# A change to a kernel

A Trainium2 kernel in raw Bass. Each change is traced through the code before it is run; then its result is given, and at the end why.

## The inputs

From the reference program:

~~~python
D_MODEL = 1024
BATCH = 1
SEQ = 512
DEPTH = 2
DEC_BATCH = 8
DEC_SEQ = 8
PAST_LEN = 4096
PAGE_SIZE = 128
D_MIX = D_MODEL
D_HALF = D_MIX // 2
LRU_HEADS = 8
LRU_HEAD_DIM = D_HALF // LRU_HEADS
LRU_CONV = 4
RG_C = 8.0
SC_CONV = 3
FFN_CONV = 3
D_FF = 2816
N_IN = 5 * D_HALF
EPS = 1e-6
kernel_name = "hybrid_rglru_shortconv_convffn_step"
_drawn_inputs = setup_inputs
def setup_inputs(seed: int = 0) -> dict:
    key = jax.random.key(seed)
    ks = iter(jax.random.split(key, 40))
    nrm = lambda shape, s: jax.random.normal(next(ks), shape, jnp.float32) * s
    d = {}
    d["x_prompt"] = nrm((BATCH, SEQ, D_MODEL), 1.0)
    d["x_sample"] = nrm((DEC_BATCH, DEC_SEQ, D_MODEL), 1.0)
    d["c_prompt"] = nrm((BATCH, D_MODEL), 1.0)
    d["c_sample"] = nrm((DEC_BATCH, D_MODEL), 1.0)
    d["state_lru_h"] = nrm((DEPTH, DEC_BATCH, D_HALF), 0.5)
    d["state_lru_conv"] = nrm((DEPTH, DEC_BATCH, LRU_CONV - 1, D_HALF), 0.5)
    d["state_sc_conv"] = nrm((DEPTH, DEC_BATCH, SC_CONV - 1, D_HALF), 0.5)
    d["state_ffn_conv"] = nrm((DEPTH, DEC_BATCH, FFN_CONV - 1, D_FF), 0.5)
    d["w_ada"] = nrm((DEPTH, D_MODEL, 6 * D_MODEL), 0.5 * D_MODEL ** -0.5)
    d["b_ada"] = nrm((DEPTH, 6 * D_MODEL), 0.01)
    d["norm1_g"] = 1.0 + nrm((DEPTH, D_MODEL), 0.01)
    d["norm2_g"] = 1.0 + nrm((DEPTH, D_MODEL), 0.01)
    d["w_in"] = nrm((DEPTH, D_MODEL, N_IN), D_MODEL ** -0.5)
    d["lru_conv_w"] = nrm((DEPTH, LRU_CONV, D_HALF), LRU_CONV ** -0.5)
    d["lru_conv_b"] = nrm((DEPTH, D_HALF), 0.01)
    d["lru_wa"] = nrm((DEPTH, LRU_HEADS, LRU_HEAD_DIM, LRU_HEAD_DIM), LRU_HEAD_DIM ** -0.5)
    d["lru_ba"] = nrm((DEPTH, D_HALF), 0.01)
    d["lru_wx"] = nrm((DEPTH, LRU_HEADS, LRU_HEAD_DIM, LRU_HEAD_DIM), LRU_HEAD_DIM ** -0.5)
    d["lru_bx"] = nrm((DEPTH, D_HALF), 0.01)
    u = jax.random.uniform(next(ks), (DEPTH, D_HALF), jnp.float32, 0.9, 0.999)
    a0 = u ** (1.0 / RG_C)
    d["lru_lambda"] = jnp.log(a0) - jnp.log1p(-a0)
    d["sc_conv_w"] = nrm((DEPTH, SC_CONV, D_HALF), SC_CONV ** -0.5)
    d["w_out"] = nrm((DEPTH, D_MIX, D_MODEL), D_MIX ** -0.5)
    d["ffn_w_up"] = nrm((DEPTH, D_MODEL, 2 * D_FF), D_MODEL ** -0.5)
    d["ffn_conv_w"] = nrm((DEPTH, FFN_CONV, D_FF), FFN_CONV ** -0.5)
    d["ffn_w_down"] = nrm((DEPTH, D_FF, D_MODEL), D_FF ** -0.5)
    d["final_g"] = 1.0 + nrm((D_MODEL,), 0.01)
    return d
def setup_inputs(seed=0):
    import zlib
    import numpy as np
    out = dict(_drawn_inputs(seed))
    spreads = {}
    factors = {'norm1_g': 3.772,
     'norm2_g': 26.719,
     'lru_ba': 43.319,
     'lru_bx': 30.467,
     'final_g': 31.062,
     'lru_conv_b': 4.554}
    for name, (base, spread) in spreads.items():
        noise = np.random.default_rng([zlib.crc32(name.encode()), seed]).standard_normal(out[name].shape)
        drawn = base * np.exp(spread * noise) if base else spread * noise
        out[name] = __import__('jax').numpy.asarray(drawn.astype(out[name].dtype))
    for name, factor in factors.items():
        out[name] = (out[name] * factor).astype(out[name].dtype)
    return out
~~~

## The kernel

This version passes the check below. Parts that the changes do not touch are left out, as marked.

~~~python
import math
from contextlib import ExitStack
import concourse.bass as bass
from concourse import mybir
F32 = mybir.dt.float32
F32R = mybir.dt.float32r
ALU = mybir.AluOpType
ACT = mybir.ActivationFunctionType
P = 128
EPS = 1e-6
RG_C = 8.0
def hybrid_trunk_kernel(nc, a, o):
    L, D = a["w_ada"].shape[:2]
    SEQ = a["x_prompt"].shape[1]
    NB, TS = a["x_sample"].shape[:2]
# ... lines 16 to 18 left out
    KX, KH, KF = D // P, DH // P, DFF // P
    HALF = (SEQ + NB * TS) // 2
    HP, HB = SEQ // 2, NB // 2
    HS = HALF - HP
# ... lines 23 to 25 left out
    PADW = SB0 + NB * SW
    NJ = 1 + NB
# ... lines 28 to 31 left out
    V_FW, V_SH, V_SLC, V_SSC, V_SF, V_SP, V_NSP, VN = 108, 174, 206, 302, 366, 718, 722, 726
    VT = [(0, 108, 4, 0), (1, 98, 4, 108), (2, 96, 4, 206), (3, 64, 4, 302),
# ... lines 34 to 42 left out
    TL, PL = 96, 48
    MOD_SH1, MOD_G1, MOD_SH2, MOD_SC2, MOD_G2 = 0, 16, 24, 32, 40
    MOD_SC1 = 8
    with ExitStack() as ctx:
# ... lines 47 to 53 left out
        def sem(name):
            return ctx.enter_context(nc.semaphore(name))
# ... lines 56 to 68 left out
        VEC = sb("vec", [P, L, VN])
        CUR = sb("vec_now", [P, VN])
        MOD = sb("mod", [P, 6 * KX, NJ])
        GS = sb("gain", [P, KX, NJ])
# ... lines 73 to 75 left out
        IDN = sb("ident", [P, P])
# ... lines 77 to 83 left out
        XTMP = sb("x_tmp", [P, 2, NST_])
        SEL = sb("fold", [P, NJ])
        WORK = sb("work", [P, 15 * PADW])
        def wk(i):
            return WORK[:, i * PADW:(i + 1) * PADW]
        CIN = [wk(0), wk(1)]
        XC = [wk(2 + c) for c in range(KH)]
        Z = [wk(6 + c) for c in range(KH)]
        TR, TI, TT = wk(10), wk(11), wk(12)
        HID = [wk(13), wk(14)]
        UC, GE = [wk(2), wk(3)], [wk(4), wk(5)]
        ACC = wk(2)[:, 0:TOK]
        SQ = [wk(11)[:, 0:TOK], wk(12)[:, 0:TOK]]
        RS0 = wk(2)[:, 0:TOK]
        SS = SMALL[:, 128:134]
        NHF = NH[:].rearrange("p k h n -> p (k h n)")
# ... lines 100 to 106 stand in the diff
        XROW = WORK[:, 0:6 * D].rearrange("p (a n) -> p a n", a=6)
        VROW = WORK[:, 6 * D:6 * D + 15 * P].rearrange("p (a n) -> p a n", a=15)
        X_ORDER = [0, 1, 4, 2, 3, 5]
        def vrow(l, i):
            return i if l else (13 if i == 0 else 6 + i)
        YROW = [RAW[:, i // 2].rearrange("p k n -> p (k n)")[:, (i % 2) * D:(i % 2 + 1) * D] for i in range(4)] \
            + [AW[:, 0:D], AW[:, D:2 * D]]
        PS = ctx.enter_context(nc.psum_tensor("ps", [P, 8, 512], F32))
        B_R, B_I, B_MISC, B_ADA = 4, 5, 6, 7
        B_GATE = [B_R, B_I]
        def block_of(q):
            return slice(q * HD, (q + 1) * HD)
        def halves(t):
            return t[:, 0:TOK].rearrange("p (h n) -> p h n", h=2)
        def pr(t3):
            return t3[:, :, 0:HP]
# ... lines 123 to 126 left out
        def spad(t):
            return t[:, SB0:PADW].rearrange("p (b n) -> p b n", b=NB)
        def sp4(t):
            return t[:, SB0:PADW].rearrange("p (h b n) -> p h b n", h=2, b=HB)[:, :, :, PADS:SW]
# ... lines 131 to 134 left out
        def token_tiles():
            return [(i, i // 2, (i % 2) * P, P) if i < 4 else (i, i - 4, HP, HS) for i in range(6)]
        def half_tiles(h):
            return [(t0, w, 3 * h + t0 // P) for _, hh, t0, w in token_tiles() if hh == h]
        def turned(i):
            return PS[:, 2 * (i % 3):2 * (i % 3) + 2, :].rearrange("p b (q n) -> p (b q) n", n=P)
        def scaled_rows(m):
            return T1_HEAD if m == 1 else T1
        def stat_bank(m, h):
            return PS[:, 2 if m == 2 * L + 1 and h else B_R + h, 400:406]
        def acc_of(h):
            return halves(ACC)[:, h]
        def k_pair(t, p, h):
            return t[:, 2 * p:2 * p + 2, h, :]
        def pair_and_half(m, j):
            return (j // 2, j % 2) if m == 1 else (j % 4, j // 4)
        Y_ORDER = [0, 1, 4, 2, 3, 5]
        Y_BANK = [6, 4, 6, 0, 4, 6]
        tile_done = sem("tile_done")
        half_done, norm_p = sem("half_done"), sem("norm_p")
        half_free = [sem("half_free0"), sem("half_free1")]
# ... lines 156 to 162 stand in the diff
        blk_full, gate_done, gate_read, xc_ready = sem("blk_full"), sem("gate_done"), sem("gate_read"), sem("xc_ready")
        lru_act, m2_ready, scan_ready = sem("lru_act"), sem("m2_ready"), sem("scan_ready")
        conv_out, gelu_out = sem("conv_out"), sem("gelu_out")
        lru_prod, prod_hi, mid_ready = sem("lru_prod"), sem("prod_hi"), sem("mid_ready")
        norm_f, norm_hi, norm_ready = sem("norm_f"), sem("norm_hi_ready"), sem("norm_ready")
        x_ready, sq_ready, acc_ready = sem("x_ready"), sem("sq_ready"), sem("acc_ready")
        stat_done, std_ready, diag_ready, rs_done = sem("stat_done"), sem("std_ready"), sem("diag_ready"), sem("rs_done")
        ns_ready, ns_rows, ns_out, ns_stored = sem("ns_ready"), sem("ns_rows"), sem("ns_out"), sem("ns_stored")
        dve_step, act_step, pool_step = sem("dve_step"), sem("act_step"), sem("pool_step")
        c_in, ident_ready = sem("c_in"), sem("ident_ready")
        x_in = [sem(f"x_in{i}") for i in range(6)]
        c_cols, c_sig, c_ready, v_cols, v_ready = sem("c_cols"), sem("c_sig"), sem("c_ready"), sem("v_cols"), sem("v_ready")
        x_cols, lam_e = sem("x_cols"), sem("lam_e")
        x_moved = sem("x_moved")
        fg_in, y_cols, y_rows, y_out = sem("fg_in"), sem("y_cols"), sem("y_rows"), sem("y_out")
        first_full = [sem(f"first_full{b}") for b in range(4)]
        first_used, first_rows, first_cols, first_mod = sem("first_used"), sem("first_rows"), sem("first_cols"), sem("first_mod")
        head_hi, head_lo, rs_copied, lam_ready = sem("head_hi"), sem("head_lo"), sem("rs_copied"), sem("lam_ready")
        v_first, v_in = sem("v_first"), [sem(f"v_in{l}") for l in range(L)]
        t1_ready, ns_read = sem("t1_ready"), sem("ns_read")
        NVEC, NFIRST = 16, 9
# ... lines 184 to 187 left out
            return l * TL + t + 5
        def read(l, t):
            return l * (TL // 2) + t // 2 + 2
        def vectors(engine, l, part, landed):
            def rows(name):
                return a[name][l].rearrange("(k p) -> k p", p=P)
            fs = a["state_ffn_conv"][l].rearrange("b k (c p) -> (b k c) p", p=P)
            for i, r, src in (
                    (0, V_BADA, rows("b_ada")), (0, V_N1, rows("norm1_g")), (0, V_N2, rows("norm2_g")),
                    (0, V_CW, a["lru_conv_w"][l].rearrange("k (c p) -> (k c) p", p=P)),
                    (0, V_CB, rows("lru_conv_b")), (0, V_BA, rows("lru_ba")), (0, V_BX, rows("lru_bx")),
                    (0, V_LAM, rows("lru_lambda")),
                    (0, V_SW, a["sc_conv_w"][l].rearrange("k (c p) -> (k c) p", p=P)),
                    (1, 0, a["ffn_conv_w"][l].rearrange("k (c p) -> (k c) p", p=P)),
                    (1, V_SH - V_FW, a["state_lru_h"][l].rearrange("b (c p) -> (b c) p", p=P)),
                    (2, 0, a["state_lru_conv"][l].rearrange("b k (c p) -> (b k c) p", p=P)),
# ... lines 204 to 219 stand in the diff
                sp.dma_start(RAW[:, s, 0:src.shape[1], :], src).then_inc(raw_full[s], 16)
            def first_block(b):
                if b >= 2:
                    sp.wait_ge(first_used, b - 1)
                ada0 = a["w_ada"][0].rearrange("(k p) c -> p k c", p=P)
                for j in range(2):
                    c0 = j * D + 256 * b
                    sp.dma_start(FIRST[b % 2][:, :, j, :], ada0[:, :, c0:c0 + 256]).then_inc(first_full[b], 16)
            def load_rows(part, s):
                src = a["w_in"][0, :, 256 * s:256 * s + 256].rearrange("(k p) c -> p k c", p=P)
                k = slice(0, KX // 2) if part == 0 else slice(KX // 2, KX)
                sp.dma_start(RAW[:, s, k, :], src[:, k, :]).then_inc(raw_full[s] if part else raw_rows[s], 16)
            first_block(0)
            load_rows(0, 0)
            load_rows(0, 1)
# ... lines 235 to 239 left out
            vectors(sp, 0, slice(NFIRST, None), v_in[0])
            for l in range(L):
# ... lines 242 to 251 left out
                for g, K in enumerate(GROUPS):
                    f0 = sum(GROUPS[:g])
                    with sp.Fori(0, K // 2) as q:
# ... lines 255 to 265 left out
            sp.wait_ge(lo_done, L * PL + 2)
            sp.dma_start(FGB, a["final_g"].rearrange("(u n) -> u n", u=1).broadcast_to([P, D])).then_inc(fg_in, 16)
            ys = o["y_sample"].rearrange("b t n -> (b t) n")
            for j, y in enumerate(Y_ORDER):
                i, h, t0, w = token_tiles()[y]
                sp.wait_ge(y_rows, j + 1)
                dst = o["y_prompt"][0, i * P:(i + 1) * P, :] if i < 4 else ys[h * HS:(h + 1) * HS, :]
                sp.dma_start(dst, YROW[i][0:w, :]).then_inc(y_out, 16)
            sp.wait_ge(y_out, 16 * 6)
        @block.gpsimd
        def _(pool):
            pool.sem_inc(ns_stored, 1)
            nc.gpsimd.memset(IDN[:], 0.0).then_inc(pool_step, 1)
            pool.wait_ge(pool_step, 1)
            nc.gpsimd.affine_select(out=IDN[:], in_=IDN[:], compare_op=ALU.not_equal, fill=1.0, base=0,
                                    pattern=[[-1, P]], channel_multiplier=1).then_inc(ident_ready, 1)
# ... lines 282 to 287 stand in the diff
                pool.wait_ge(ada_slices, n + 1)
                pool.dma_start(AW[:], a["w_ada"].rearrange("l (k p) c -> (l k) p c", p=P)
                               [bass.ds(chunk, 1), :, r * 2048:(r + 1) * 2048]
                               .rearrange("o p c -> p (o c)")).then_inc(ada_w_full, 16)
            pool.wait_ge(pool_step, 2)
            pool.wait_ge(first_full[3], 32)
            for l in range(1, L):
                vectors(pool, l, slice(None), v_in[l])
            for l in range(L):
                pool.wait_ge(gate_done, l * 8 + 1)
                for m, w in enumerate(("lru_wa", "lru_wx")):
                    for q in range(2):
                        src = a[w][l:l + 1].rearrange("o (c q) i j -> q i (o c) j", q=2)[q]
                        pool.dma_start(BLK[q * HD:(q + 1) * HD, m, :, q * HD:(q + 1) * HD], src).then_inc(blk_full, 16)
                for i, (lr, r) in enumerate(ada_rounds(l)):
                    with pool.Fori(0, KX) as k:
# ... lines 304 to 313 left out
        def _(pe):
            T = nc.tensor
# ... lines 316 to 320 left out
            def chunk(i, s, k, xh, xl, start, stop):
                r, c = i // 2, (i % 2) * P
                for h in range(2):
                    out = PS[:, 2 * s + h, 0:HALF]
                    T.matmul(out, WH[:, r, k, c:c + P], xh[:, k, h, :], start=start, stop=False)
                    T.matmul(out, WH[:, r, k, c:c + P], xl[:, k, h, :], start=False, stop=False)
                    last = T.matmul(out, WL[:, r, k, c:c + P], xh[:, k, h, :], start=False, stop=stop)
# ... lines 328 to 337 left out
            def half_chunk(i, s, k, h, xh, xl):
                r, c, out = i // 2, (i % 2) * P, PS[:, 2 * s + h, 0:HALF]
                T.matmul(out, WH[:, r, k, c:c + P], xh[:, k, h, :], start=(k == 0), stop=False)
                T.matmul(out, WH[:, r, k, c:c + P], xl[:, k, h, :], start=False, stop=False)
                return T.matmul(out, WL[:, r, k, c:c + P], xh[:, k, h, :], start=False, stop=(k == KX - 1))
# ... lines 343 to 377 left out
            def ada_slice(n, k):
                pe.wait_ge(ada_w_full, (n - KX) * 16 + 16)
                for g in range(4):
                    last = T.matmul(PS[32 * g:32 * g + 32, B_ADA, :], CT[:, k, :], AW[:, g * 512:(g + 1) * 512],
                                    start=(k == 0), stop=(k == KX - 1))
                last.then_inc(ada_slices, 1)
            def first_product(b):
# ... lines 385 to 387 left out
                for r in range(2):
                    for g in range(4):
                        last = T.matmul(PS[32 * g:32 * g + 32, B_ADA, :], CT[:, 4 * r + g, :],
# ... lines 391 to 393 left out
            def first_turn(b):
# ... lines 395 to 397 left out
                for q in range(4):
                    last = T.matmul(PS[:, B_MISC, 16 * q:16 * q + NJ], ADS[:, q * P:(q + 1) * P], SEL[:], start=True, stop=True)
                last.then_inc(first_cols, 1)
            def ada_turn(m):
                pe.wait_ge(ada_rows_ready, m)
                for q in range(4):
                    last = T.transpose(PS[:, B_MISC, q * P:(q + 1) * P], ADS[:, q * P:(q + 1) * P], IDN[:])
                last.then_inc(ada_cols_done, 1)
            def norm_stats(m, h):
                pe.wait_ge(acc_ready, m * 2 + (h - 1))
                for t0, w, c in half_tiles(h):
                    last = T.matmul(stat_bank(m, h)[0:w, c:c + 1], acc_of(h)[:, t0:t0 + w], AVG[:, 0:1],
                                    start=True, stop=True)
                last.then_inc(stat_done, 1)
            def norm_mean(m, h):
                pe.wait_ge(acc_ready, m * 2 + (h - 1))
                T.matmul(PS[:, B_R + h, 0:HALF], AVG[:], acc_of(h), start=True, stop=True).then_inc(stat_done, 1)
            def norm_spread(m, h):
                pe.wait_ge(diag_ready, h + 1)
                for t0, w, c in half_tiles(h):
                    last = T.matmul(PS[:, B_R + h, t0:t0 + w], ONE[0:w, :], DIAG0[0:w, c, 0:w],
# ... lines 419 to 434 left out
            T.transpose(PS[:, B_MISC, 0:72], VROW[0:72, 14, :], IDN[0:72, 0:72]).then_inc(c_cols, 1)
            def x_tile(j):
                i, h, t0, w = token_tiles()[X_ORDER[j]]
                pe.wait_ge(x_in[i], 16)
                if j >= 3:
                    pe.wait_ge(x_moved, j - 2)
                for k in range(KX):
                    last = T.transpose(turned(j)[:, k, 0:w], XROW[0:w, i, k * P:(k + 1) * P], IDN[0:w, 0:w])
                last.then_inc(x_cols, 1)
            def keep_busy(n):
                for _ in range(n):
                    T.matmul(PS[:, B_ADA, 0:P], AVG[:], AVG[:], start=True, stop=True)
            def first_part(k, h, tiles):
                for i in tiles:
                    half_chunk(i, i, k, h, NH, NL)
            keep_busy(6)
# ... lines 451 to 459 stand in the diff
            norm_spread(1, 0)
            pe.wait_ge(rs_copied, 1)
            x_tile(5)
# ... lines 463 to 472 stand in the diff
                first_part(k, 0, (0, 1))
            pe.wait_ge(lo_half, 1)
            for k in range(2):
                first_part(k, 0, (2,))
            first_product(1)
            pe.wait_ge(norm_ready, 2)
            first_part(0, 1, (0, 1, 2))
            first_turn(1)
            first_part(1, 1, (0, 1, 2))
            first_product(2)
            first_three(2, 2)
            first_three(3)
            first_product(3)
            first_three(4, 3)
            first_three(5)
            first_three(6)
            pe.wait_ge(first_mod, 4)
            pe.wait_ge(v_in[0], 16 * (NVEC - NFIRST))
            for i, n, b, c in VT[1:]:
                last = T.transpose(PS[:, b + 2, c:c + n], VROW[0:n, vrow(0, i), :], IDN[0:n, 0:n])
            last.then_inc(v_cols, 1)
            first_three(7)
            pe.wait_ge(v_ready, 3)
# ... lines 496 to 499 left out
            def y_part(j, ks):
                i, h, t0, w = token_tiles()[Y_ORDER[j]]
                for k in ks:
                    last = T.transpose(PS[0:w, Y_BANK[j] + k // 4, (k % 4) * P:(k % 4 + 1) * P], X[:, k, h, t0:t0 + w], IDN[:])
# ... lines 504 to 506 left out
            for l in range(L):
# ... lines 508 to 520 left out
                for t in range(4, T_WOUT + 4):
# ... lines 522 to 532 left out
                    if l == 0 and t == 5:
                        pe.wait_ge(v_in[1], 16 * NVEC)
                        pe.wait_ge(psum_free[0], 3)
                        for i, n, b, c in VT:
                            last = T.transpose(PS[:, b, c:c + n], VROW[0:n, vrow(1, i), :], IDN[0:n, 0:n])
                        last.then_inc(v_cols, 1)
                    if t in (9, 11, 13, 15):
                        c = (t - 9) // 2
                        if l == 0 and t == 9:
                            pe.wait_ge(v_ready, 5)
# ... lines 543 to 549 left out
                        for m in range(2):
                            for q in range(2):
                                rows, out = block_of(q), block_of(q ^ m)
                                T.matmul(PS[out, B_GATE[q], :], BLK[rows, m, c, q * HD:(q + 1) * HD], XC[c][rows, PADS:SB0],
                                         start=True, stop=True)
                        for m in range(2):
                            T.matmul(PS[:, B_MISC, m * NST_:(m + 1) * NST_], BLK[:, m, c, :],
# ... lines 557 to 579 left out
                for g, K in enumerate(GROUPS):
# ... lines 581 to 585 left out
                    with pe.Fori(0, 2 if g < 2 else 1) as q:
                        for i in range(4):
                            tile(l * PL + q * 2 + T_DN[g] // 2, i, MH, ML, range(K),
                                 (mid_ready, l * 30 + made) if i == 0 else None)
                            if g == 2 and i == 1:
# ... lines 591 to 593 left out
                                for j, (c0, n) in enumerate(NST):
                                    last = T.transpose(PS[0:n, B_MISC if j < 4 else B_R, (j % 4) * P:(j % 4 + 1) * P],
                                                       NS[:, c0:c0 + n], IDN[:])
# ... lines 597 to 611 left out
                if (h, i, k) == (1, 2, KX - 1):
                    pe.wait_ge(y_rows, 1)
                    y_tile(2)
            half_tiles_of_last_four((L - 1) * PL + T_DN[2] // 2 + 2, L * 2 + 1, after_last)
            pe.wait_ge(psum_free[0], read(L - 1, T_DN[2] + KX - 2))
            pe.wait_ge(x_ready, L * 24 - 1)
            y_part(3, range(KX - 1))
            pe.wait_ge(y_rows, 2)
            y_part(4, range(KX - 1))
            norm_stats(L * 2 + 1, 1)
            for j in (3, 4):
                y_part(j, [KX - 1]).then_inc(y_cols, 1)
            pe.wait_ge(y_rows, 3)
            y_tile(5)
        @block.scalar
        def _(act):
# ... lines 628 to 634 stand in the diff
                act.wait_ge(tile_done, l * TL + q * 4 + (2 * n + 2))
                A(WH[:, s], RAW[:, s], ACT.Copy).then_inc(hi_done, 1)
            def split_halves(l, n, part):
                s = n % 2
                if part == 0:
                    act.wait_ge(raw_full[s], l * (8 * PL) + 16 * (n // 2 + 1))
                    act.wait_ge(tile_done, l * TL + (2 * n + 2))
                    A(WH[:, s, 0:KX // 2], RAW[:, s, 0:KX // 2], ACT.Copy).then_inc(hi_half, 1)
                else:
                    A(WH[:, s, KX // 2:KX], RAW[:, s, KX // 2:KX], ACT.Copy).then_inc(hi_done, 1)
            def first_row(b):
                act.wait_ge(first_used, b + 1)
                if b:
                    act.wait_ge(first_cols, b)
                A(ADS[:], PS[:, B_ADA, :], ACT.Copy).then_inc(first_rows, 1)
            def ada_rows(m):
                act.wait_ge(ada_slices, m * 8 + 1)
                act.wait_ge(ada_cols_done, m - 1)
                A(ADS[:], PS[:, B_ADA, :], ACT.Copy).then_inc(ada_rows_ready, 1)
            def std(m, h):
                act.wait_ge(stat_done, m * 2 + (h - 1))
                A(STD[:, 3 * h:3 * h + 2], stat_bank(m, h)[:, 3 * h:3 * h + 2], ACT.Sqrt, bias=EPST[:])
                A(STD[0:HS, 3 * h + 2:3 * h + 3], stat_bank(m, h)[0:HS, 3 * h + 2:3 * h + 3], ACT.Sqrt,
                  bias=EPST[0:HS, :]).then_inc(std_ready, 1)
            def root_mean(m, h):
                act.wait_ge(stat_done, m * 2 + (h - 1))
                A(RS[h], PS[:, B_R + h, 0:HALF], ACT.Sqrt, bias=EPST[:]).then_inc(std_ready, 1)
            def square(e, i):
                act.wait_ge(x_ready, e * 12 + (i + 1))
                if i < 4:
                    A(halves(SQ[i % 2]), X[:, i], ACT.Square).then_inc(sq_ready, 1)
                else:
                    h = (i - 4) // 4
                    A(halves(SQ[i % 2])[:, h], X[:, 4 + i % 4, h], ACT.Square).then_inc(sq_ready, 1)
# ... lines 669 to 675 stand in the diff
                    k = 2 * p + e
                    ins = A(f[:, e, 0:HP], t[:, e, 0:HP], ACT.Identity, scale=GS[:, k, 0:1], bias=MOD[:, sh + k, 0:1])
                ins.then_inc(norm_p, 1)
                act.wait_ge(norm_p, n + 1)
                act.wait_ge(norm_f, n + 1)
                A(k_pair(NH, p, h), f, ACT.Copy).then_inc(norm_hi, 1)
            def end_and_norm(l, e, split0, split1, sh, between):
                m = e + 2
                for i in range(4, 8):
                    square(e, i)
                root_mean(m, 0)
                square(e, 8)
                norm_round(m, sh, 0)
                split(*split0)
                square(e, 9)
                norm_round(m, sh, 1)
# ... lines 692 to 702 left out
            A(SMALL[:, 0:72], PS[:, B_MISC, 0:72], ACT.Sigmoid).then_inc(c_sig, 1)
            act.preload_act_table(ACT.Sqrt)
            act.wait_ge(dve_step, 2)
            def token_squares(j):
                i, h, t0, w = token_tiles()[X_ORDER[j]]
                act.wait_ge(x_in[i], 16)
                c = 3 * h + t0 // P
                ins = A(SQX[j][0:w], XROW[0:w, i, :], ACT.Square, accum_out=SS[0:w, c:c + 1])
                if t0 == HP:
                    ins.then_inc(sq_ready, 1)
                    act.wait_ge(sq_ready, h + 1)
                    A(STD[:, 3 * h:3 * h + 2], SS[:, 3 * h:3 * h + 2], ACT.Sqrt, bias=EPST[:], scale=1.0 / D)
                    A(STD[0:HS, c:c + 1], SS[0:HS, c:c + 1], ACT.Sqrt, bias=EPST[0:HS, :], scale=1.0 / D).then_inc(std_ready, 1)
            def spread_row(h):
                act.wait_ge(rs_done, h + 1)
                A(halves(RS0)[:, h], PS[:, B_R + h, 0:HALF], ACT.Copy).then_inc(rs_copied, 1)
            for j in range(5):
# ... lines 720 to 732 stand in the diff
            head_split(1, 0)
            norm_round(1, MOD_SH1, 1)
            for b in range(1, 4):
                first_row(b)
                if b == 2:
                    head_split(0, 1)
                    head_split(1, 1)
                for h in range(2):
                    norm_round(1, MOD_SH1, 2 * b + h)
            act.wait_ge(v_cols, 2)
            A(VEC[:, 0, 108:366], PS[:, B_MISC, 108:366], ACT.Copy).then_inc(v_ready, 1)
            A(VEC[:, 0, 366:718], PS[:, B_ADA, 0:352], ACT.Copy).then_inc(v_ready, 1)
            for l in range(L):
                split(l, 2)
                for c in range(KH):
# ... lines 748 to 750 left out
                    A(pp(CIN[c % 2]), pr(slot(c)), ACT.Copy)
                    A(sp4(CIN[c % 2]), sm(slot(c)), ACT.Copy).then_inc(psum_free[c % 2], 1)
                split(l, 3)
                act.wait_ge(ns_stored, l + 1)
                for c in range(KH):
                    act.wait_ge(tile_done, done(l, T_CS + c))
                    A(pp(Z[c]), pr(slot(c % 2)), ACT.Copy)
                    A(sp4(Z[c]), sm(slot(c % 2)), ACT.Copy).then_inc(psum_free[c % 2], 1)
                    if c == 1:
                        split(l, 4)
                if l == 0:
                    act.wait_ge(v_cols, 3)
                    A(VEC[:, 1, 0:366], PS[:, B_R, 0:366], ACT.Copy).then_inc(v_ready, 1)
                    A(VEC[:, 1, 366:718], PS[:, B_I, 0:352], ACT.Copy).then_inc(v_ready, 1)
                    act.wait_ge(v_ready, 5)
                    for j in range(L):
                        A(SMALL[:, 80 + 4 * j:84 + 4 * j], VEC[:, j, V_LAM:V_LAM + 4], ACT.Abs).then_inc(act_step, 1)
# ... lines 768 to 770 left out
                def gates(c):
# ... lines 772 to 776 left out
                    for m, (row, v) in enumerate(((TR, V_BA), (TI, V_BX))):
# ... lines 778 to 781 left out
                        A(spad(row)[:, :, PADS:SW], PS[:, B_MISC, m * NST_:(m + 1) * NST_].rearrange("p (b t) -> p b t", t=TS),
# ... lines 783 to 789 left out
                def sc_round(c):
                    act.wait_ge(psum_free[c % 2], read(l, T_BS + c))
                    A(MH[:, 4 + c], halves(HID[c % 2]), ACT.Copy).then_inc(prod_hi, 1)
# ... lines 793 to 812 left out
                for c in range(KH):
# ... lines 814 to 821 left out
                    A(MH[:, c], halves(HID[c % 2]), ACT.Copy).then_inc(prod_hi, 1)
# ... lines 823 to 837 left out
                def up_quad(g, q, made, v_slot):
                    if v_slot == 0:
                        split(l, T_UP[g] // 2 + 1, q)
                    for e in range(2):
                        act.wait_ge(tile_done, l * TL + q * 4 + (T_UP[g] + e + 5))
                        A(pp(CIN[e]), pr(slot(e)), ACT.Copy)
                        A(sp4(CIN[e]), sm(slot(e)), ACT.Copy).then_inc(psum_free[e], 1)
# ... lines 845 to 848 left out
                    for e in range(2):
                        act.wait_ge(psum_free[e], l * PL + q * 2 + (T_UP[g] // 2 + 3))
                        A(MH[:, bass.ds(q * 2 + e, 1)].rearrange("p o h n -> p (o h) n"), halves(HID[e]), ACT.Copy)\
                            .then_inc(prod_hi, 1)
                made = 0
                for g, K in enumerate(GROUPS):
# ... lines 855 to 865 left out
                    else:
# ... lines 867 to 872 left out
                        for i, (c0, n) in enumerate(NST):
                            A(NSR[0:n, i, :], PS[0:n, B_MISC if i < 4 else B_R, (i % 4) * P:(i % 4 + 1) * P],
                              ACT.Copy).then_inc(ns_read, 1)
# ... lines 876 to 885 left out
        def _(dve):
# ... lines 887 to 903 left out
            def split_half(m, l, n, part):
                s, k = n % 2, slice(0, KX // 2) if part == 0 else slice(KX // 2, KX)
# ... lines 906 to 908 left out
            def low(dst_lo, src, hi, signal):
                V.tensor_tensor(dst_lo, src, hi.bitcast(F32), ALU.subtract).then_inc(signal, 1)
            def product(row, g2, g4, src, signal):
                V.tensor_tensor(pr(halves(row)), g2, pr(src), ALU.mult)
                V.tensor_tensor(sm(halves(row)), g4, sm(src), ALU.mult).then_inc(signal, 1)
            def modulation(m, c0, bias):
                dve.wait_ge(ada_cols_done, m)
                out = MOD[:, c0:c0 + 16, :].rearrange("p (g q) j -> p g q j", g=4)
                src = PS[:, B_MISC, :].rearrange("p (q g j) -> p g q j", q=4, g=4)[:, :, :, 0:NJ]
                b = bias.rearrange("p (g q u) -> p g q u", g=4, u=1).broadcast_to([P, 4, 4, NJ])
                V.tensor_tensor(out, src, b, ALU.add).then_inc(mod_ready, 1)
            def gains(c0, v):
                step(V.tensor_scalar(GS[:], MOD[:, c0:c0 + KX, :], 1.0, None, ALU.add))
                g = CUR[:, v:v + KX].rearrange("p (k u) -> p k u", u=1).broadcast_to([P, KX, NJ])
                step(V.tensor_tensor(GS[:], GS[:], g, ALU.mult))
# ... lines 924 to 935 left out
            def rstd(m, h):
# ... lines 937 to 939 left out
                if m == 1:
                    V.tensor_tensor(DIAG0[:, c:c + 3], IDN[:].rearrange("p (u n) -> p u n", u=1).broadcast_to([P, 3, P]),
                                    RST[:, c:c + 3].rearrange("p (i u) -> p i u", u=1).broadcast_to([P, 3, P]),
                                    ALU.mult).then_inc(diag_ready, 1)
# ... lines 944 to 949 left out
            def scaled(m, j, rs):
                n, (p, h) = m * 8 - 8 + j, pair_and_half(m, j)
                factor = rs[h].rearrange("p (u n) -> p u n", u=1).broadcast_to([P, 2, HALF])
                V.tensor_tensor(halves(scaled_rows(m)[j % 2]), k_pair(X, p, h), factor, ALU.mult).then_inc(t1_ready, 1)
                dve.wait_ge(t1_ready, n + 1)
            def sample_part(m, sh, j):
                p, h = pair_and_half(m, j)
                f, t = sm(halves(HID[j % 2])), sm(halves(scaled_rows(m)[j % 2]))
                step(V.tensor_tensor(f, t, seqs(GS, p, h), ALU.mult))
                V.tensor_tensor(f, f, seqs(MOD[:, sh:sh + KX], p, h), ALU.add).then_inc(norm_f, 1)
            def norm_low(m, j):
                p, h = pair_and_half(m, j)
                dve.wait_ge(norm_hi, m * 8 - 8 + j + 1)
                low(k_pair(NL, p, h), halves(HID[j % 2]), k_pair(NH, p, h), norm_ready)
            def normalise(m, sh, h, fill):
                scaled(m, 4 * h, RS)
                for p in range(5):
                    if p < 4:
                        sample_part(m, sh, 4 * h + p)
                    if p:
                        norm_low(m, 4 * h + p - 1)
# ... lines 971 to 973 left out
            def residual(wait, s, xm, mod, free, signal=None):
                dve.wait_ge(tile_done, wait)
                V.scalar_tensor_tensor(out=pr(xm), in0=pr(slot(s)), scalar=mod(0, 1), in1=pr(xm),
                                       op0=ALU.mult, op1=ALU.add)
                tmp = XTMP[:, s].rearrange("p (h b t) -> p h b t", h=2, t=TS)
                V.tensor_tensor(tmp, sm(slot(s)), perseq(mod(1, NJ)), ALU.mult).then_inc(psum_free[s], 1)
# ... lines 980 to 985 left out
            def half_residual(l, e, t, c, i):
# ... lines 987 to 992 left out
                V.scalar_tensor_tensor(out=x[:, 0:HP], in0=PS[:, 2 * s + h, 0:HP], scalar=MOD[:, c + mm, 0:1], in1=x[:, 0:HP],
                                       op0=ALU.mult, op1=ALU.add)
                tmp = XTMP[:, s].rearrange("p (h b t) -> p h b t", h=2, t=TS)[:, h]
                gate = MOD[:, c + mm, 1 + h * HB:1 + (h + 1) * HB].rearrange("p (b u) -> p b u", u=1).broadcast_to([P, HB, TS])
                ins = V.tensor_tensor(tmp, PS[:, 2 * s + h, HP:HALF].rearrange("p (b t) -> p b t", t=TS), gate, ALU.mult)
# ... lines 998 to 1003 left out
                xs = x[:, HP:HALF].rearrange("p (b t) -> p b t", t=TS)
                V.tensor_tensor(xs, xs, tmp, ALU.add).then_inc(x_ready, 1)
# ... lines 1006 to 1036 left out
            def conv3(out, row, w):
                step(V.tensor_scalar(out[:, PADS:], row[:, PADS:], w(2), None, ALU.mult))
                for k in range(2):
                    ins = V.scalar_tensor_tensor(out=out[:, PADS:], in0=row[:, k + 1:PADW - 2 + k], scalar=w(k),
                                                 in1=out[:, PADS:], op0=ALU.mult, op1=ALU.add)
                    if k == 0:
                        step(ins)
                return ins
            step(V.memset(CT[:], 0.0))
            step(V.memset(STD[:], 1.0))
            dve.wait_ge(c_sig, 1)
            step(V.tensor_tensor(CT[:, :, 0], PS[:, B_MISC, 0:8], SMALL[:, 0:8], ALU.mult))
            V.tensor_tensor(CT[:, :, 1:NJ], PS[:, B_MISC, 8:72].rearrange("p (b k) -> p k b", k=KX),
                            SMALL[:, 8:72].rearrange("p (b k) -> p k b", k=KX), ALU.mult).then_inc(c_ready, 1)
            V.tensor_tensor(SEL[:], IDN[:, 0:NJ], IDN[:, 32:32 + NJ], ALU.add).then_inc(dve_step, 1)
            step.n += 1
            dve.wait_ge(dve_step, step.n)
            for g in (2, 3):
                step(V.tensor_tensor(SEL[:], SEL[:], IDN[:, 32 * g:32 * g + NJ], ALU.add))
            def move_tile(j):
                i, h, t0, w = token_tiles()[X_ORDER[j]]
                dve.wait_ge(x_cols, j + 1)
# ... lines 1059 to 1065 stand in the diff
            rstd(1, 1)
            def head_low(s, part):
                k = slice(0, KX // 2) if part == 0 else slice(KX // 2, KX)
                dve.wait_ge(*((hi_done, s + 1) if part else ((hi_half, 1) if s else (head_hi, 1))))
                V.tensor_tensor(WL[:, s, k], RAW[:, s, k], WH[:, s, k].bitcast(F32), ALU.subtract)\
                    .then_inc(lo_done if part else (lo_half if s else head_lo), 1)
            def first_modulation(b):
                dve.wait_ge(first_cols, b + 1)
                out = MOD[:, 0:2 * KX, :].rearrange("p (s k) j -> p s k j", s=2)[:, :, 2 * b:2 * b + 2, :]
                src = PS[:, B_MISC, 0:64].rearrange("p (s e j) -> p s e j", s=2, e=2)[:, :, :, 0:NJ]
                bias = VEC[:, 0, 0:2 * KX].rearrange("p (s k u) -> p s k u", s=2, u=1)[:, :, 2 * b:2 * b + 2, :]\
                    .broadcast_to([P, 2, 2, NJ])
                V.tensor_tensor(out, src, bias, ALU.add).then_inc(first_mod, 1)
                dve.wait_ge(first_mod, b + 1)
# ... lines 1080 to 1086 stand in the diff
            scaled(1, 0, rs0)
            dve.wait_ge(v_ready, 1)
# ... lines 1089 to 1097 stand in the diff
            norm_low(1, 1)
            for b in range(1, 4):
                first_modulation(b)
                sample_part(1, MOD_SH1, 2 * b)
                if b == 2:
                    head_low(0, 1)
                scaled(1, 2 * b + 1, rs0)
                sample_part(1, MOD_SH1, 2 * b + 1)
                norm_low(1, 2 * b)
                if b == 2:
                    head_low(1, 1)
                if b < 3:
                    scaled(1, 2 * b + 2, rs0)
                norm_low(1, 2 * b + 1)
            dve.wait_ge(v_ready, 3)
            step(V.tensor_copy(CUR[:, 0:V_SP], VEC[:, 0, 0:V_SP]))
# ... lines 1114 to 1117 left out
            def softplus():
# ... lines 1119 to 1125 left out
                step(V.tensor_tensor(Zs, E, Q, ALU.mult))
                step(V.tensor_tensor(Z2, Zs, Zs, ALU.mult))
                step(V.tensor_scalar(Q, Z2, 1.0 / 17, None, ALU.mult))
                for d in (15, 13, 11, 9, 7, 5, 3):
                    step(V.scalar_tensor_tensor(out=Q, in0=Q, scalar=1.0 / d, in1=Z2, op0=ALU.add, op1=ALU.mult))
                step(V.scalar_tensor_tensor(out=Q, in0=Q, scalar=1.0, in1=Zs, op0=ALU.add, op1=ALU.mult))
                for l in range(L):
                    m0, q0 = M0[:, 4 * l:4 * l + 4], Q[:, 4 * l:4 * l + 4]
                    step(V.tensor_scalar(m0, VEC[:, l, V_LAM:V_LAM + 4], -1.0, 0.0, ALU.mult, ALU.max))
                    step(V.scalar_tensor_tensor(out=m0, in0=q0, scalar=2.0, in1=m0, op0=ALU.mult, op1=ALU.add))
                    step(V.tensor_scalar(VEC[:, l, V_SP:V_SP + 4], m0, RG_C, None, ALU.mult))
                    step(V.tensor_scalar(VEC[:, l, V_NSP:V_NSP + 4], m0, -RG_C, None, ALU.mult))
                V.tensor_copy(CUR[:, V_SP:VN], VEC[:, 0, V_SP:VN]).then_inc(lam_ready, 1)
            for l in range(L):
# ... lines 1140 to 1143 left out
                for c in range(KH):
# ... lines 1145 to 1151 left out
                    step(V.tensor_scalar(out, row[:, PADS:], cw[3], CUR[:, V_CB + c:V_CB + c + 1], ALU.mult, ALU.add))
                    for k in range(3):
                        ins = V.scalar_tensor_tensor(out=out, in0=row[:, k:PADW - 3 + k], scalar=cw[k], in1=out,
                                                     op0=ALU.mult, op1=ALU.add)
# ... lines 1156 to 1168 left out
                def c_times_h(c):
# ... lines 1170 to 1172 left out
                    V.tensor_tensor(pp(Z[c]), pp(Z[c]), pr(slot(s)), ALU.mult)
                    V.tensor_tensor(sp4(Z[c]), sp4(Z[c]), sm(slot(s)), ALU.mult).then_inc(psum_free[s], 1)
# ... lines 1175 to 1178 left out
                def lru_m2(c):
                    dve.wait_ge(lru_act, l * 8 + (2 * c + 1))
                    step(V.tensor_tensor(CIN[1][:, PADS:], TR[:, PADS:], TR[:, PADS:], ALU.mult))
                    V.scalar_tensor_tensor(out=TT[:, PADS:], in0=CIN[1][:, PADS:], scalar=1.0, in1=TT[:, PADS:],
                                           op0=ALU.add, op1=ALU.mult).then_inc(m2_ready, 1)
                    step(V.tensor_tensor(TI[:, PADS:], TI[:, PADS:], XC[c][:, PADS:], ALU.mult))
                def lru_scan(c):
                    dve.wait_ge(lru_act, l * 8 + (2 * c + 2))
                    step(V.tensor_tensor(TI[:, PADS:], TI[:, PADS:], TT[:, PADS:], ALU.mult))
# ... lines 1188 to 1191 left out
                    V.tensor_tensor_scan(XC[c][:, PADS:], TR[:, PADS:], TI[:, PADS:], 0.0, ALU.mult, ALU.add)\
# ... lines 1193 to 1261 left out
                if l < L - 1:
                    step(V.tensor_copy(BNEXT[:], VEC[:, l + 1, 0:16]))
# ... lines 1264 to 1290 left out
                for g, K in enumerate(GROUPS):
# ... lines 1292 to 1318 left out
                    else:
# ... lines 1320 to 1322 left out
                        if l < L - 1:
                            step(V.tensor_copy(CUR[:], VEC[:, l + 1, :]))
# ... lines 1325 to 1336 left out
            def y_row(j):
                i, h, t0, w = token_tiles()[Y_ORDER[j]]
                dve.wait_ge(y_cols, j + 1)
                V.scalar_tensor_tensor(out=YROW[i][0:w].rearrange("p (b n) -> p b n", b=2),
                                       in0=PS[0:w, Y_BANK[j]:Y_BANK[j] + 2, :],
                                       scalar=RST[0:w, 3 * h + t0 // P:3 * h + t0 // P + 1],
                                       in1=FGB[0:w].rearrange("p (b n) -> p b n", b=2),
                                       op0=ALU.mult, op1=ALU.mult).then_inc(y_rows, 1)
# ... lines 1345 to 1363 left out
_INS = ["x_prompt", "x_sample", "c_prompt", "c_sample", "state_lru_h", "state_lru_conv", "state_sc_conv",
# ... lines 1365 to 1367 left out
def kernel(**inputs):
# ... lines 1369 to 1376 left out
    L, DB, _, DH = inputs["state_lru_conv"].shape
    DFF = inputs["state_ffn_conv"].shape[3]
    shapes = [inputs["x_prompt"].shape, inputs["x_sample"].shape]
# ... lines 1380 to 1386 left out
~~~

## The check

Each version is built for the chip and then run in the instruction-level simulator with its race detector on. The run must end, and the outputs must be finite and agree with the reference within bounds. A version can fail by a data race, a semaphore race, a deadlock, NaN or inf, wrong values, a read of memory that it has not written, or a refusal by the build. The simulator fills memory that was never written with NaN and refuses most reads of bytes that still belong to an earlier tile.

## Change 1, to the kernel above

~~~diff
--- before.py
+++ after.py
@@ -100,7 +100,7 @@
         SQX = [NHF[:, j * D:(j + 1) * D] for j in range(4)] + [AW[:, 0:D], AW[:, D:2 * D]]
         T1 = [wk(3)[:, 0:TOK], wk(5)[:, 0:TOK]]
         T1_HEAD = [wk(0)[:, 0:TOK], wk(1)[:, 0:TOK]]
-        DIAG0 = WORK[:, 13 * PADW:13 * PADW + 6 * P].rearrange("p (i n) -> p i n", i=6)
+        DIAG0 = WORK[:, 6 * D + 15 * P:6 * D + 21 * P].rearrange("p (i n) -> p i n", i=6)
         RS = [wk(4)[:, 0:HALF], wk(10)[:, 0:HALF]]
         NSR = WORK[:, 7 * PADW:7 * PADW + 6 * P].rearrange("p (i n) -> p i n", i=6)
         FGB = WORK[:, 0:D]
@@ -156,7 +156,7 @@
         hi_half, lo_half = sem("hi_half"), sem("lo_half")
         psum_free = [sem("psum_free0"), sem("psum_free1")]
         raw_full = [sem("raw_full0"), sem("raw_full1")]
-        raw_rows = [sem("raw_rows0"), sem("raw_rows1")]
+        raw_rows, gain_ready = [sem("raw_rows0"), sem("raw_rows1")], sem("gain_ready")
         hi_done, lo_done = sem("hi_done"), sem("lo_done")
         ada_w_full, ada_slices = sem("ada_w_full"), sem("ada_slices")
         ada_rows_ready, ada_cols_done, mod_ready = sem("ada_rows_ready"), sem("ada_cols_done"), sem("mod_ready")
@@ -204,16 +204,18 @@
                     (3, 0, a["state_sc_conv"][l].rearrange("b k (c p) -> (b k c) p", p=P)),
                     (4, 0, fs[0:128]), (5, 0, fs[128:256]), (6, 0, fs[256:352]))[part]:
                 engine.dma_start(VROW[r:r + src.shape[0], vrow(l, i), :], src).then_inc(landed, 16)
+        def x_load(engine, j):
+            i, h, t0, w = token_tiles()[X_ORDER[j]]
+            xs = a["x_sample"].rearrange("b t n -> (b t) n")
+            src = a["x_prompt"][0, i * P:(i + 1) * P, :] if i < 4 else xs[h * HS:(h + 1) * HS, :]
+            engine.dma_start(XROW[0:w, i, :], src).then_inc(x_in[i], 16)
         @block.sync
         def _(sp):
             for r, src in ((0, a["c_prompt"]), (8, a["c_sample"])):
                 src = src.rearrange("b (k p) -> (b k) p", p=P)
                 sp.dma_start(VROW[r:r + src.shape[0], 14, :], src).then_inc(c_in, 16)
-            xs = a["x_sample"].rearrange("b t n -> (b t) n")
-            for y in X_ORDER:
-                i, h, t0, w = token_tiles()[y]
-                src = a["x_prompt"][0, i * P:(i + 1) * P, :] if i < 4 else xs[h * HS:(h + 1) * HS, :]
-                sp.dma_start(XROW[0:w, i, :], src).then_inc(x_in[i], 16)
+            for j in range(2, 6):
+                x_load(sp, j)
             def load(p, s, src):
                 src = src.rearrange("o (k p) c -> p (o k) c", p=P)
                 sp.wait_ge(lo_done, p + 1)
@@ -282,6 +284,7 @@
             nc.gpsimd.memset(ONE[:], 1.0).then_inc(ident_ready, 1)
             nc.gpsimd.memset(AVG[:], 1.0 / D).then_inc(ident_ready, 1)
             nc.gpsimd.memset(EPST[:], EPS).then_inc(ident_ready, 1)
+            vectors(pool, 0, slice(0, NFIRST), v_first)
             nc.gpsimd.memset(BLK[:], 0.0).then_inc(pool_step, 1)
             def ada_load(n, l, r, k):
                 chunk = l * KX + k
@@ -451,9 +454,6 @@
             for j in range(3):
                 x_tile(j)
             pe.wait_ge(c_ready, 1)
-            pe.wait_ge(v_first, 16 * NFIRST)
-            n = VT[0][1]
-            T.transpose(PS[:, B_MISC, 0:n], VROW[0:n, vrow(0, 0), :], IDN[0:n, 0:n]).then_inc(v_cols, 1)
             for j in (3, 4):
                 x_tile(j)
             pe.wait_ge(x_moved, 3)
@@ -463,10 +463,13 @@
             keep_busy(4)
             pe.wait_ge(x_moved, 6)
             norm_spread(1, 1)
+            pe.wait_ge(v_first, 16 * NFIRST)
+            n = VT[0][1]
+            T.transpose(PS[:, B_MISC, 0:n], VROW[0:n, vrow(0, 0), :], IDN[0:n, 0:n]).then_inc(v_cols, 1)
             first_product(0)
             pe.wait_ge(v_ready, 1)
             first_turn(0)
-            keep_busy(16)
+            keep_busy(14)
             pe.wait_ge(norm_ready, 1)
             pe.wait_ge(head_lo, 1)
             for k in range(2):
@@ -628,7 +631,8 @@
             A = nc.scalar.activation
             act.sem_inc(ada_rows_ready, 1)
             act.preload_act_table(ACT.Sigmoid)
-            vectors(act, 0, slice(0, NFIRST), v_first)
+            x_load(act, 0)
+            x_load(act, 1)
             def split(l, n, q=0):
                 s = n % 2
                 act.wait_ge(raw_full[s], l * (8 * PL) + q * 16 + 16 * (n // 2 + 1))
@@ -669,7 +673,9 @@
             def norm_round(m, sh, j):
                 n, (p, h) = m * 8 - 8 + j, pair_and_half(m, j)
                 f, t = (halves(r[j % 2]) for r in (HID, scaled_rows(m)))
-                act.wait_ge(*((norm_f if m == 1 else t1_ready), n + 1))
+                if m == 1:
+                    act.wait_ge(gain_ready, p + 1)
+                act.wait_ge(t1_ready, n + 1)
                 if j >= 2:
                     act.wait_ge(norm_ready, n - 1)
                 for e in range(2):
@@ -720,13 +726,13 @@
                 token_squares(j)
             spread_row(0)
             token_squares(5)
-            act.wait_ge(v_cols, 1)
-            A(VEC[:, 0, 0:108], PS[:, B_MISC, 0:108], ACT.Copy).then_inc(v_ready, 1)
             def head_split(s, part):
                 k = slice(0, KX // 2) if part == 0 else slice(KX // 2, KX)
                 act.wait_ge((raw_full if part else raw_rows)[s], 16)
                 A(WH[:, s, k], RAW[:, s, k], ACT.Copy).then_inc(hi_done if part else (hi_half if s else head_hi), 1)
             spread_row(1)
+            act.wait_ge(v_cols, 1)
+            A(VEC[:, 0, 0:108], PS[:, B_MISC, 0:108], ACT.Copy).then_inc(v_ready, 1)
             first_row(0)
             head_split(0, 0)
             norm_round(1, MOD_SH1, 0)
@@ -1059,7 +1065,6 @@
                 V.tensor_copy(X[:, :, h, t0:t0 + w], turned(j)[:, :, 0:w]).then_inc(x_moved, 1)
             for j in range(3):
                 move_tile(j)
-            dve.wait_ge(v_cols, 1)
             rstd(1, 0)
             for j in range(3, 6):
                 move_tile(j)
@@ -1080,7 +1085,8 @@
                 gain = GS[:, 2 * b:2 * b + 2, :]
                 step(V.tensor_scalar(gain, MOD[:, MOD_SC1 + 2 * b:MOD_SC1 + 2 * b + 2, :], 1.0, None, ALU.add))
                 g = VEC[:, 0, V_N1 + 2 * b:V_N1 + 2 * b + 2].rearrange("p (k u) -> p k u", u=1).broadcast_to([P, 2, NJ])
-                step(V.tensor_tensor(gain, gain, g, ALU.mult))
+                V.tensor_tensor(gain, gain, g, ALU.mult).then_inc(gain_ready, 1)
+                dve.wait_ge(gain_ready, b + 1)
             rs0 = [halves(RS0)[:, h] for h in range(2)]
             dve.wait_ge(x_moved, 6)
             dve.wait_ge(rs_copied, 1)
@@ -1089,9 +1095,9 @@
             first_modulation(0)
             sample_part(1, MOD_SH1, 0)
             head_low(0, 0)
+            norm_low(1, 0)
             dve.wait_ge(rs_copied, 2)
             scaled(1, 1, rs0)
-            norm_low(1, 0)
             sample_part(1, MOD_SH1, 1)
             head_low(1, 0)
             scaled(1, 2, rs0)
~~~

### Trace

1. Hunks in order.
   - `DIAG0` moves inside `WORK`.
   - Semaphore `gain_ready` is added.
   - `x_load` is factored out. SP loads j=2..5 and ACT loads j=0,1, on `x_in`.
   - The nine `v_first` vector loads move from ACT to Pool.
   - PE's `v_first` wait and its transpose into bank 6 move after `norm_spread(1, 1)`. `keep_busy` goes 16→14 (bank 7).
   - `norm_round` for m=1 waits on `gain_ready` and `t1_ready` first instead of `norm_f`.
   - ACT's copy of `VEC[:, 0, 0:108]` moves after `spread_row(1)`.
   - DVE's `v_cols` wait before `rstd(1, 0)` goes.
   - The gain multiply signals `gain_ready`.
   - `norm_low(1, 0)` moves before the `rs_copied` 2 wait and `scaled(1, 1)`.

2. Geometry. SEQ is 512, HALF 288, HP 256 and HS 32. The definitions of SB0 and SW are left out. The three-tap look-back `row[:, k:PADW - 3 + k]` against `row[:, PADS:]` needs PADS=3, so PADW = 515 + 8·11 = 603. `WORK` has 9045 columns. `XROW` is 0..6144 and `VROW` is 6144..8064. Old `DIAG0` was 7839..8607, over VROW slots 13 (7808..7936) and 14. New `DIAG0` is 8064..8832, inside `WORK` and past `VROW`.

3. Does the removed DVE wait `dve.wait_ge(v_cols, 1)` leave an overwrite? It protected slot 13, which `vrow(0, 0)` gives, from `rstd`'s DIAG0 write. `rstd(1, 0)` now writes 8064..8448 and `rstd(1, 1)` writes 8448..8832, with no VROW bytes in either. The next DVE reader of vector data waits `v_ready` 1. The removal is covered by the new address.

4. New DIAG0 overlaps `HID[0]` (7839..8415) and `HID[1]` (8442..9018). Can a HID write precede PE's reads in `norm_spread`? ACT's first HID write is `norm_round(1, MOD_SH1, 0)`, after `spread_row(1)`, which executes `act.wait_ge(rs_done, h + 1)` with value 2. DVE's first is `sample_part(1, MOD_SH1, 0)`, after `dve.wait_ge(v_ready, 1)`. That increment comes from the ACT copy issued after the `rs_done` 2 wait. Both spreads have finished by then.

5. HID[0] also covers slot 13 from column 7839. ACT waits `v_cols` 1 before the VEC copy and writes HID later, so PE's transpose has read slot 13. DVE's sample columns, 8095..8127 and 8383..8415, do not touch VROW.

6. Input loads. `X_ORDER` is [0,1,4,2,3,5]. ACT loads tiles 0 and 1, SP loads 4, 2, 3, 5; each has its own `x_in` and reaches 16 once. `token_squares` and `x_tile` wait on those same semaphores, whichever queue issued the load. T1_HEAD and RS0 reuse XROW bytes only after readers that waited on them.

7. Vectors on Pool. `slice(0, NFIRST)` gives nine DMAs, 48+8+8+16+4+4+4+4+12 = 108 rows, and PE waits 16·9 = 144. Is a shared semaphore ambiguous here? The Trainium skill's DMA page warns that partial counts say nothing about a single DMA, but 144 is the total of all, so it means all have landed. They are plain fp32 copies, which SWDGE handles. Pool waits for nothing new, and `pool_step` counts are unchanged.

8. Bank 6. The c columns there are read by ACT's Sigmoid (`c_sig`) and by DVE up to `c_ready`. PE still waits `c_ready` 1 before tiles 3 and 4, hence before the moved transpose. ACT reads 0:108 after `v_cols` 1, and `pe.wait_ge(v_ready, 1)` still precedes `first_turn(0)`, the next bank-6 write. `first_product(0)` meanwhile uses bank 7. `spread_row(1)` reads bank 5 under `rs_done`. No two engines share a bank here. `first_turn`'s opening lines are left out, but they are not changed, and `keep_busy(14)` keeps its place behind it.

9. Cycle check on the start.
   - ACT squares j=0..2 and gives `std_ready` 1; DVE's `rstd(1, 0)` gives `diag_ready` 1.
   - PE, after tiles 3 and 4 and `x_moved` 3, spreads; ACT's `spread_row(0)` gives `rs_copied` 1.
   - PE issues `x_tile(5)`; DVE moves it (`x_moved` 6). ACT's `token_squares(5)` gives `std_ready` 2 and DVE `diag_ready` 2.
   - PE spreads h=1, transposes vectors and runs `first_product(0)`.
   - ACT does `spread_row(1)`, the VEC copy and `first_row(0)`. PE turns, DVE modulates.
   
   Every wait has a producer that is upstream.

10. Does `norm_round` without the early `norm_f` wait read GS or MOD too soon? Round j uses pair p=j//2 and k=2p+e. `first_modulation(b)` waits `first_mod` b+1 and then writes GS[2b:2b+2], ending in `.then_inc(gain_ready, 1)`. ACT waits `gain_ready` p+1, so both MOD and GS of pair p are complete. The scaled rows come under `t1_ready` n+1: round 0 needs 1, round 3 needs 4, round 7 needs 8, and DVE issues `scaled` 0..7 in order.

11. ACT and DVE now write HID[j%2] at the same time. ACT writes columns 0:HP of each half and DVE writes HP:HALF, which are disjoint. The joint copy into NH still follows `act.wait_ge(norm_p, n + 1)` and `act.wait_ge(norm_f, n + 1)`. For reuse, round 2 waits `norm_ready` 1, round 5 waits 4 and round 7 waits 6, so the low part of round j-2 has finished.

12. Reuse of T1_HEAD by DVE. `scaled(1, 2)` overwrites row 0 after `norm_low(1, 0)` waited `norm_hi` 1, so ACT round 0 is finished with it. `scaled(1, 3)` follows `norm_low(1, 1)`, `scaled(1, 4)` follows `norm_low(1, 2)`, and `scaled(1, 7)` follows `norm_low(1, 5)`. `scaled(1, 1)` writes row 1 for the first time.

13. Does moving `norm_low(1, 0)` form a cycle? It waits `norm_hi` 1. ACT needs `gain_ready` 1, `t1_ready` 1 and `norm_f` 1, all made earlier by DVE. `head_low(0, 0)` needs `head_hi` 1, and ACT's `head_split(0, 0)` comes before its round 0. ACT then runs `head_split(1, 0)` and round 1; the latter needs `t1_ready` 2, which DVE issues next, and `norm_f` 2 from `sample_part(1, MOD_SH1, 1)`. `head_low(1, 0)` needs `hi_half`, already supplied. For b=1, PE's `first_turn(1)` needs `norm_ready` 2, which DVE gives before `first_modulation(1)`.

14. The same-engine read of GS after the gain multiply: `step` is replaced by `.then_inc(gain_ready, 1)` and `dve.wait_ge(gain_ready, b + 1)`, an equal wait. `step.n` drops with its increment, so its relative counts agree; ACT's `dve_step` 2 wait comes from the initial memsets. `gain_ready` has one producer and rises 1..4.

15. Weighing. No ordering gap, cycle, wrong index or illegal operand appears in the printed lines. The riskiest new access is ACT's HID write over the relocated DIAG0, closed by `act.wait_ge(rs_done, h + 1)` in `spread_row(1)`. Next is the earlier GS read, closed by `act.wait_ge(gain_ready, p + 1)`. The forecast is that the version passes.

Verdict before the run: it passes the check (chance of passing: 93 in 100).

### Result

The version passed the check. It also gave the right result on a Trainium2 chip.

## Why change 1 passed

A near version failed with a data race:

~~~text
RaceCondition: Single-core race (core 0)
WRITE(work_78) without proper synchronization with prior op WRITE(work_78) that updates v_first to 16, but this WRITE only waited on v_first >= 0. The prior op is SDMA packets on SWDGE queue 0 (qPoolDynamic) engines 0,1,2,3,4,5,6,7,8,9,10,11,12,13,14,15 (#0 on engine 0).
Prior Instruction I-395 :  PL DMACopy out=[dt.float32@work_78_set+7808:[[9045, 48], [1, 128]]] in=[dt.float32@in_b_ada_set:[[128, 48], [1, 128]]] queue=qPoolDynamic mode=Copy oob_is_err=True cce_op=AluOpType.bypass single_packet=False ant_dge_precooked=False  update:S[v_first]+=16
[cut]
~~~

From that version to this one:

~~~diff
--- before.py
+++ after.py
@@ -101,5 +101,5 @@
         T1 = [wk(3)[:, 0:TOK], wk(5)[:, 0:TOK]]
         T1_HEAD = [wk(0)[:, 0:TOK], wk(1)[:, 0:TOK]]
-        DIAG0 = WORK[:, 13 * PADW:13 * PADW + 6 * P].rearrange("p (i n) -> p i n", i=6)
+        DIAG0 = WORK[:, 6 * D + 15 * P:6 * D + 21 * P].rearrange("p (i n) -> p i n", i=6)
         RS = [wk(4)[:, 0:HALF], wk(10)[:, 0:HALF]]
         NSR = WORK[:, 7 * PADW:7 * PADW + 6 * P].rearrange("p (i n) -> p i n", i=6)
~~~

The easiest break was the removal of `dve.wait_ge(v_cols, 1)` before `rstd(1, 0)`. In the old kernel that wait kept DVE from writing `DIAG0` until PE had transposed `VROW` slot 13, which in turn had waited for `v_first`. `WORK` has rows of 9045 elements, so PADW is 603. Old `DIAG0` starts at 7839 and runs to 8607, while slot 13 is 7808..7936. They share 7839..7936.

The line that keeps this version right is `DIAG0 = WORK[:, 6 * D + 15 * P:6 * D + 21 * P]`. It spans 8064..8832, directly after `VROW` ends at 8064 and below 9045.

The near version differs only in keeping the old `DIAG0`. Its message names I-395, the Pool DMA of `in_b_ada` to offset 7808, 48 rows of 128, and a later write that waited only on `v_first >= 0`. The second instruction is cut. The two versions differ only in the address of `DIAG0`, and of its halves only the first, 7839..8223, reaches slot 13, so the later write is the `DIAG0` multiply of `rstd(1, 0)`.

The deciding rule comes from the message and the code: a DMA's write and a later overlapping write by another engine need a wait between them. The DMA skill page adds that data has landed only once the full semaphore increment has arrived.

The moved address also needs its later reuse ordered. `HID` overlaps it, and ACT's wait on `rs_done` 2 and DVE's on `v_ready` 1 put those writes after both spreads.

The trace in hindsight. The forecast was right. Step 3 decided it: it named the overlap of old `DIAG0` with slot 13, and the new address that makes the removed wait unnecessary. Step 4 closed the new overlap with `HID`. Recounted: 7839, 8064..8832, 108 rows, 144, and the `norm_ready` values 1, 4 and 6 all hold. Step 14 rests partly on the left-out body of `step`, and step 4 on the left-out end of `norm_spread`, where `rs_done` is likely raised. Step 2 inferred PADW from tap offsets; the row of 9045 elements in the message confirms 603. The result settles the doubts about `gain_ready` and the earlier `norm_low(1, 0)`: the simulator found no race or deadlock, and the chip run gave the right result.

To carry over. When a change drops a cross-engine wait and moves DMA loads to another queue, compute the column ranges of every view of the shared buffer. Check that the first write after the removed wait misses the DMA's destination, and that later users of any new range are ordered too.
